# A change to a kernel

A Trainium2 kernel in Tile for eight cores. Each change is traced through the code before it is run; then its result is given, and at the end why.

## The inputs

From the reference program:

~~~python
D_MODEL = 1024
BATCH = 1
SEQ = 1024
DEPTH = 2
CTX_LEN = 256
GRID_W = 64
EPS = 1e-6
MIN_FORGET = 1e-20
D_MIX = D_MODEL
HG_HEADS = 4
HG_DIM = 64
HG_WIDTH = HG_HEADS * HG_DIM
HG_CHUNK = 64
MLA_HEADS = 6
MLA_NOPE = 64
MLA_ROPE = 32
MLA_V = 64
MLA_Q_RANK = 256
MLA_KV_RANK = 128
MLA_WIDTH = MLA_HEADS * MLA_V
NA_HEADS = 6
NA_DIM = 64
NA_WIDTH = NA_HEADS * NA_DIM
NA_WIN_R = 8
NA_WIN_C = 16
HG_IN = 5 * HG_WIDTH
MLA_IN = MLA_Q_RANK + MLA_KV_RANK + MLA_ROPE
NA_IN = 3 * NA_WIDTH
D_IN = HG_IN + MLA_IN + NA_IN
ROPE_BASE = 10000.0
Q_BLOCK = 128
N_EXPERTS = 16
EC_CAPACITY = 2
F_EXPERT = 1024
kernel_name = 'hybrid_hgrn2_mla_natten_ec_dit'
_drawn_inputs = setup_float32
def setup_float32(seed: int = 0) -> dict:
    key = jax.random.key(0)
    ks = jax.random.split(key, 22)
    def nrm(k, shape, scale):
        return jax.random.normal(k, shape, jnp.float32) * scale
    return {
        'x': nrm(ks[0], (BATCH, SEQ, D_MODEL), 1.0),
        'c': nrm(ks[1], (BATCH, D_MODEL), 1.0),
        'ctx': nrm(ks[2], (BATCH, CTX_LEN, D_MODEL), 1.0),
        'c_ctx': nrm(ks[3], (D_MODEL,), 1.0),
        'ada_w': nrm(ks[4], (DEPTH, D_MODEL, 6 * D_MODEL), 0.5 * D_MODEL ** -0.5),
        'ada_b': nrm(ks[5], (DEPTH, 6 * D_MODEL), 0.02),
        'norm_mix_g': 1.0 + nrm(ks[6], (DEPTH, D_MODEL), 0.02),
        'norm_ffn_g': 1.0 + nrm(ks[7], (DEPTH, D_MODEL), 0.02),
        'w_in': nrm(ks[8], (DEPTH, D_MODEL, D_IN), D_MODEL ** -0.5),
        'hgrn_lb_logits': nrm(ks[9], (2, DEPTH, HG_WIDTH), 0.1),
        'hgrn_onorm_g': 1.0 + nrm(ks[10], (DEPTH, HG_DIM), 0.02),
        'mla_qnorm_g': 1.0 + nrm(ks[11], (DEPTH, MLA_Q_RANK), 0.02),
        'mla_w_uq': nrm(ks[12], (DEPTH, MLA_Q_RANK, MLA_HEADS * (MLA_NOPE + MLA_ROPE)), MLA_Q_RANK ** -0.5),
        'mla_kvnorm_g': 1.0 + nrm(ks[13], (DEPTH, MLA_KV_RANK), 0.02),
        'mla_w_ukv': nrm(ks[14], (DEPTH, MLA_KV_RANK, MLA_HEADS * (MLA_NOPE + MLA_V)), MLA_KV_RANK ** -0.5),
        'na_rpb': nrm(ks[15], (DEPTH, NA_HEADS, 2 * NA_WIN_R - 1, 2 * NA_WIN_C - 1), 0.1),
        'w_out': nrm(ks[16], (DEPTH, D_MIX, D_MODEL), D_MIX ** -0.5),
        'router_w': nrm(ks[17], (DEPTH, D_MODEL, N_EXPERTS), D_MODEL ** -0.5),
        'exp_w1': nrm(ks[18], (DEPTH, N_EXPERTS, D_MODEL, F_EXPERT), D_MODEL ** -0.5),
        'exp_w3': nrm(ks[19], (DEPTH, N_EXPERTS, D_MODEL, F_EXPERT), D_MODEL ** -0.5),
        'exp_w2': nrm(ks[20], (DEPTH, N_EXPERTS, F_EXPERT, D_MODEL), F_EXPERT ** -0.5),
        'final_norm_g': 1.0 + nrm(ks[21], (D_MODEL,), 0.02),
    }
def setup_float32(seed=0):
    import zlib
    import numpy as np
    out = dict(_drawn_inputs(seed))
    spreads = {}
    factors = {'ada_b': 2.783,
     'norm_mix_g': 7.059,
     'norm_ffn_g': 5.713,
     'hgrn_lb_logits': 6.769,
     'hgrn_onorm_g': 8.0,
     'mla_qnorm_g': 8.0,
     'mla_kvnorm_g': 8.0,
     'na_rpb': 8.0,
     'final_norm_g': 2.746}
    for name, (base, spread) in spreads.items():
        noise = np.random.default_rng([zlib.crc32(name.encode()), seed]).standard_normal(out[name].shape)
        drawn = base * np.exp(spread * noise) if base else spread * noise
        out[name] = __import__('jax').numpy.asarray(drawn.astype(out[name].dtype))
    for name, factor in factors.items():
        out[name] = (out[name] * factor).astype(out[name].dtype)
    return out
def setup_inputs():
    return {k: jnp.asarray(v).astype(jnp.bfloat16) for k, v in setup_float32(0).items()}
~~~

## The kernel

This version passes the check below. Parts that the changes do not touch are left out, as marked.

~~~python
import numpy as np
import ml_dtypes
import concourse.bass as bass
from concourse import mybir
from concourse.kernels.custom_comms import mesh
BF = mybir.dt.bfloat16
F32 = mybir.dt.float32
HF_ = mybir.dt.float16
I32 = mybir.dt.int32
ALU = mybir.AluOpType
ACT = mybir.ActivationFunctionType
AX = mybir.AxisListType
GROUPS = [list(range(8))]
LEVELS = [64, 32, 16, 8, 4, 2, 1]
EPS = 1e-6
LN8 = float(np.log(8.0))
# ... lines 17 to 20 left out
def input_shard_spec():
    return {
# ... lines 23 to 26 left out
        "exp_w1": (None, SHARD, None, None),
        "exp_w3": (None, SHARD, None, None),
        "exp_w2": (None, SHARD, None, None),
    }
def _tables():
    bf = ml_dtypes.bfloat16
    p = np.arange(128)
    eye = np.eye(128, dtype=np.float32)
    parts = {}
    parts["ident"] = eye
    parts["ones"] = np.ones((128, 128), np.float32)
    parts["rev"] = eye[::-1].copy()
    R = np.zeros((2, 128, 8, 128), np.float32)
    u, t = p[:, None], p[None, :]
    for li, s in enumerate(LEVELS):
# ... lines 42 to 47 left out
    Rc = np.zeros((2, 4, 32, 6, 4, 32), np.float32)
    Rsc = np.zeros((2, 4, 32, 4, 32), np.float32)
    Rs = np.stack([u > t, u < t]).astype(np.float32)
    for h in range(4):
        Rc[:, h, :, :, h, :] = R[:, 0:32, 2:8, 0:32]
        Rc[1, h, :, 5, h, :] = (u >= t)[0:32, 0:32]
        Rsc[:, h, :, h, :] = Rs[:, 0:32, 0:32]
    sm = np.zeros((128, 5, 32), np.float32)
    j, i = (p % 32)[:, None], np.arange(32)[None]
    for li, s in enumerate(LEVELS[3:]):
# ... lines 58 to 65 stand in the diff
    for j in range(2):
        tie[:, j, :] = ((g + 4 * j) * 32 + t)[:, None] < np.arange(256)[None, :]
    parts["tie"] = tie.reshape(128, -1)
    n1 = list(parts)
    for dr in range(2):
        parts[f"R{dr}"] = R[dr].reshape(128, -1)
        parts[f"Rc{dr}"] = Rc[dr].reshape(128, -1)
        parts[f"Rs{dr}"] = Rs[dr]
        parts[f"Rsc{dr}"] = Rsc[dr].reshape(128, -1)
    offs, o = {}, 0
    for k, v in parts.items():
        offs[k] = (o, v.shape[1])
# ... lines 78 to 84 stand in the diff
    for c in range(8):
        a = min(max(c - 2, 0), 3)
        win[c] = (a, 13 + 2 * a - 2 * c)
        x = np.arange(640)
        kr, kc = 2 * a + x // 64, x % 64
# ... lines 90 to 97 left out
    for c in range(8):
        d = p % 32
        inv = 10000.0 ** (-(2.0 * (d % 8)) / 16.0)
        tt = 128 * c + np.arange(128)
# ... lines 102 to 104 left out
        cos = np.concatenate([np.cos(ang), np.ones((128, 32))], 1)
# ... lines 106 to 131 left out
def bc(ap, axis, n):
    a = ap.unsqueeze(axis)
    shp = list(a.shape)
    shp[axis] = n
    return a.to_broadcast(shp)
def kernel(tc, ins, outs, dbg=None):
    nc = tc.nc
    V, S, G, PE, SY = nc.vector, nc.scalar, nc.gpsimd, nc.tensor, nc.sync
# ... lines 140 to 145 left out
    def dump(name, ap, layer=0, want=0):
        if dbg is not None and name in dbg and layer == want:
            SY.dma_start(out=dbg[name][tuple(slice(None) for _ in dbg[name].shape)], in_=ap)
    import contextlib
    es = contextlib.ExitStack()
    with es:
        P = es.enter_context(tc.sbuf_pool(name="persist", bufs=1))
# ... lines 153 to 158 left out
        cf = P.tile([128, cf_np.shape[1]], F32, name="cf")
# ... lines 160 to 170 left out
        S.dma_start(out=rowsA[32:44, :], in_=i_["ada_b"][:, :].rearrange(rr, p=128))
        S.dma_start(out=rowsA[0:16, :], in_=i_["norm_mix_g"][:, :].rearrange(rr, p=128))
        S.dma_start(out=rowsA[16:32, :], in_=i_["norm_ffn_g"][:, :].rearrange(rr, p=128))
        G.dma_start(out=rows[32:40, :], in_=i_["final_norm_g"][:].rearrange("(k p) -> k p", p=128))
        G.dma_start(out=rows[56:60, :], in_=i_["mla_qnorm_g"][:, :].rearrange(rr, p=128))
        G.dma_start(out=rows[60:62, :], in_=i_["mla_kvnorm_g"][:, :])
        for dr in range(2):
            G.dma_start(out=rows[62:70, dr * 64:dr * 64 + 64],
                        in_=i_["hgrn_lb_logits"][dr].rearrange("l (h d) -> (l h) d", d=64))
            G.dma_start(out=rows[70:72, dr * 64:dr * 64 + 64], in_=i_["hgrn_onorm_g"][:, :])
        def cbv(n):
            o, w = offs[n]
            return cb[:, o:o + w]
# ... lines 184 to 190 stand in the diff
        Rscm = [cbv(f"Rsc{d}") for d in range(2)]
# ... lines 192 to 197 stand in the diff
        lbv = P.tile([128, 2, 4], F32, name="lbv")
        gA = P.tile([128, 2, 2, 8, 2], F32, name="gA")
        W = es.enter_context(tc.sbuf_pool(name="weights", bufs=1))
        def hold(t, src):
            SY.dma_start(out=t, in_=src)
        def load_win(pool, l, after=None):
# ... lines 204 to 206 left out
            for nm, pieces in (("C", ((C_NK, 768), (C_CKV, 160))), ("A", ((0, 1024),)), ("B", ((C_G, 512), (C_NQ, 384)))):
                t = pool.tile([128, 8, 1024], BF, name="w_in" + nm, tag="ring", bufs=3)
                o = 0
                for c0, n in pieces:
                    for k in range(0, 8, 4):
                        if after is not None and o == 0 and (k == 4 or not first):
                            V.tensor_copy(t[0:1, k:k + 1, 0:8], after)
                        SY.dma_start(out=t[:, k:k + 4, o:o + n], in_=src[:, k:k + 4, c0:c0 + n])
                        if first and after is not None and k == 4:
# ... lines 216 to 237 left out
            src = i_["w_out"][l].rearrange("(k p) n -> p k n", p=128)
            for k in range(0, 8, 4):
                SY.dma_start(out=t[:, k:k + 4], in_=src[:, k:k + 4])
            return t
# ... lines 242 to 254 stand in the diff
            return t
        def norm_stat(pool, pm, T, rs=None):
            sq = pool.tile([128, 8, 160], BF, name="sq", tag="sq")
            for k in range(0, 8, 2):
                S.activation(sq[:, k:k + 2, 0:T], xT[:, k:k + 2, 0:T], ACT.Square)
                for i in (k, k + 1):
                    PE.matmul(pm[:, 0:T], lhsT=ones, rhs=sq[:, i, 0:T], start=(i == 0), stop=(i == 7))
            rs = pool.tile([128, 160], F32, name="rs", tag="rs") if rs is None else rs
            S.activation(rs[:, 0:T], pm[:, 0:T], ACT.Ln, bias=epst, scale=1.0 / 1024)
            S.activation(rs[:, 0:T], rs[:, 0:T], ACT.Exp, scale=-0.5)
# ... lines 265 to 267 left out
        RR = tc.sbuf_pool(name="ring0", bufs=1, side="right", reuse_waits="tile")
        ring = RR.__enter__()
        sT = P.tile([128, 2, 8], HF_, name="sT")
        def mod_layer(l, aw, Q, pm):
# ... lines 272 to 276 left out
            V.tensor_tensor(ms[:], pm, bc(rT[:, 72 + 6 * l:78 + 6 * l], 2, 2), ALU.add)
            mr = Q.tile([128, 8, 12], F32, name=f"mr{l}")
            mesh.tile_mesh_allgather_device(tc, mr[:], ms[:].rearrange("p a b -> p (a b)"),
                                            "R p f -> S p R f", replica_groups=GROUPS)
            V.tensor_copy(mod[:, l].rearrange("p a b -> p (a b)").rearrange("p (r f) -> p r f", r=8), mr[:])
            V.tensor_scalar(mod[:, l, 40:48, :], mod[:, l, 40:48, :], 16.0, None, ALU.mult)
            for j in range(2):
                gv = rT[:, 16 * j + 8 * l:16 * j + 8 * l + 8]
                V.scalar_tensor_tensor(gA[:, l, j], mod[:, l, 24 * j + 8:24 * j + 16, :], 1.0, bc(gv, 2, 2),
                                       ALU.add, ALU.mult)
            return ms
        with tc.sbuf_pool(name="pro", bufs=1) as Q, tc.psum_pool(name="ps0", bufs=2) as ps:
# ... lines 289 to 368 left out
        for l in range(2):
            cx = l == 0
# ... lines 371 to 375 left out
            with tc.sbuf_pool(name=f"mix{l}", bufs=1, reuse_waits="tile") as X, \
                    tc.sbuf_pool(name=f"mixA{l}", bufs=1, reuse_waits="tile") as A:
                mixT = X.tile([128, 8, 160], HF_, name="mixT")
                r1 = X.tile([128, 8, 1920], HF_, name="r1")
# ... lines 380 to 393 left out
                with tc.psum_pool(name=f"psA{l}", bufs=4, reuse_waits="tile") as ps, \
                        tc.sbuf_pool(name=f"mixN{l}", bufs=1, reuse_waits="tile") as N:
                    def mm(name="mm"):
                        return ps.tile([128, 2, 512], F32, name=name, tag="mm")
                    def mmb(name="mmb", dt=HF_):
                        return ps.tile([128, 2, 1024], dt, name=name, tag="mm")
# ... lines 400 to 423 left out
                    with tc.sbuf_pool(name=f"mixN1{l}", bufs=1, reuse_waits="tile") as N1:
                        hT, hL = norm_mod(N1, ps, N, l, 0, 160)
                    n2 = tc.sbuf_pool(name=f"mixN2{l}", bufs=1, reuse_waits="tile")
# ... lines 427 to 453 left out
                    pc = mm()
# ... lines 455 to 459 left out
                    PE.matmul(pc[:, 1, 0:160], lhsT=ones, rhs=sqc[:], start=True, stop=True)
# ... lines 461 to 464 left out
                    S.activation(rsc[:], pc[:, 1, 0:160], ACT.Ln, bias=epst, scale=1.0 / 128)
                    S.activation(rsc[:], rsc[:], ACT.Exp, scale=-0.5)
                    tk = N.tile([128, 3, 160], F32, name="tk")
                    V.scalar_tensor_tensor(tk[:, 2], pc[:, 0, 0:160], rT[:, 60 + l:61 + l], rsc[:], ALU.mult, ALU.mult)
                    S.copy(s1[:, 1440:1600], tk[:, 2])
                    V.tensor_tensor(s1[:, 1600:1760], tk[:, 2], s1[:, 1440:1600], ALU.subtract)
# ... lines 471 to 473 left out
                    V.tensor_tensor(tk[r96, 0], tk[r96, 0], tk[r96, 1], ALU.add)
                    V.tensor_copy(s1[r96, 1760:1920], tk[r96, 0])
                    V.tensor_tensor(s1[64:96, 1760:1920], tk[64:96, 0], s1[64:96, 1760:1920], ALU.subtract)
                    pk = mm()
# ... lines 478 to 480 left out
                    for e in range(2):
                        own, oth = slice(64 * e, 64 * e + 64), slice(64 - 64 * e, 128 - 64 * e)
                        S.copy(sk[own, :, e], v3(pk[own, 0, 0:480], 3))
                        V.tensor_tensor(sk[oth, :, e], v3(pk[own, 0, 0:480], 3), sk[own, :, e], ALU.subtract)
# ... lines 485 to 491 stand in the diff
                    projt(pz[:, 0, :], 0, 128, hdz)
                    for h in range(4):
                        projt(pz[32 * h:32 * h + 32, 1, 0:128], 128, 160,
                              lambda k: WA[:, k, 512:1024].rearrange("p (r h d) -> p h r d", r=2, h=4)[:, h])
                    zf = pz[:].rearrange("p a b -> p (a b)")[:, 0:640]
                    e_ = N2.tile([128, 640], F32, name="e_", tag="zf", bufs=2)
                    S.activation(e_[:], zf, ACT.Exp, scale=-1.0)
                    V.tensor_scalar(e_[:], e_[:], 1e20, None, ALU.min)
                    L_ = N2.tile([128, 640], F32, name="L_", tag="zf", bufs=2)
                    S.activation(L_[:], e_[:], ACT.Ln, bias=eighth, scale=0.125)
                    sg = N2.tile([128, 640], F32, name="sg", tag="sg")
                    S.activation(sg[:], L_[:], ACT.Exp, bias=mln8, scale=-1.0)
                    kt = N2.tile([128, 640], HF_, name="kt")
                    if l == 0:
                        V.tensor_tensor(kt[:], e_[:], sg[:], ALU.mult)
                        V.tensor_scalar(L_[:], L_[:], LN8, None, ALU.add)
                    else:
# ... lines 509 to 511 left out
                        V.tensor_tensor(sg[:], sg[:], lbf[:, 0], ALU.add)
                        V.tensor_scalar(sg[:], sg[:], 1e-20, 8.0, ALU.max, ALU.mult)
                        S.activation(L_[:], sg[:], ACT.Ln)
                        V.tensor_scalar(L_[:], L_[:], -1.0, LN8, ALU.mult, ALU.add)
                    S.copy(lfp[:, 0], L_[:])
                    V.tensor_tensor(lfp[:, 1], L_[:], lfp[:, 0], ALU.subtract)
                    pi_ = mm()
# ... lines 519 to 588 left out
                    for b in range(2):
                        n = 4 if b == 0 else 2
                        for sw in range(2):
                            for n_, (i, k) in enumerate(ik):
                                lw = (w_uqr if sw == 0 else wsv)[:, k, 128 * b:128 * b + 32 * n]
# ... lines 594 to 681 left out
                with tc.psum_pool(name=f"psB{l}", bufs=1, reuse_waits="tile") as ps, \
                        tc.sbuf_pool(name=f"mixB{l}", bufs=1, side="right", reuse_waits="tile") as X:
# ... lines 684 to 696 left out
                    for li in range(8):
# ... lines 698 to 720 left out
                        for h in range(4):
                            for b in range(128 // bsz):
                                o_ = h * 160 + b * bsz
# ... lines 724 to 728 left out
                            if hasctx:
                                out = c16[32 * h:32 * h + 32, :] if li == 2 else smv[(li - 3) // 3][32 * h:32 * h + 32, (li - 3) % 3, 128:160]
                                o_ = h * 160 + 128
# ... lines 732 to 788 left out
                    with tc.issue_after(lastG.ins):
                        for g in range(4):
                            o_ = 1344 + 32 * g if g < 3 else 1440 + 128
# ... lines 792 to 865 left out
                    sc_, tn_ = {}, {}
# ... lines 867 to 876 left out
                    if cx:
                        for kind in range(2):
                            for b in range(2):
# ... lines 880 to 882 left out
                                for h in hs:
                                    o_ = 32 * (h % 4)
# ... lines 885 to 899 left out
                                if kind == 0:
                                    for h in hs:
                                        pb, g, o_ = 64 * (h % 2), h // 2, 32 * (h % 4)
# ... lines 903 to 906 left out
                                else:
# ... lines 908 to 913 left out
                                    for h in hs:
                                        pb, g, o_ = 64 * (h % 2), h // 2, 32 * (h % 4)
# ... lines 916 to 970 left out
                    for g in range(2):
                        PE.matmul(pr2[:, g * 160:g * 160 + T], lhsT=blk, rhs=sqo[:, g, 0:T], start=True, stop=True)
                    ro = X.tile([128, 2, 160], F32, name="ro")
                    S.activation(ro[:, :, 0:T], v3(pr2[:, 0:320], 2)[:, :, 0:T], ACT.Ln, bias=epst, scale=1.0 / 64)
                    S.activation(ro[:, :, 0:T], ro[:, :, 0:T], ACT.Exp, scale=-0.5)
                    V.tensor_tensor(ro[:, :, 0:T], ro[:, :, 0:T], gsl[:, :, 0:T], ALU.mult)
                    V.scalar_tensor_tensor(mixT[:, 0:2, 0:T], oin[:, :, 0:T], rT[:, 70 + l:71 + l], ro[:, :, 0:T], ALU.mult, ALU.mult)
                    dump("mixT", mixT[:], l)
                    if l == 1:
                        w_out = nxt[2]
                    for d0, nd in ((0, 3), (3, 2), (5, 3)):
                        pw = St() if d0 != 3 else Sn()
                        for i in range(nd):
                            dt_ = d0 + i
                            for k in (2, 3, 4, 5, 6, 7, 0, 1):
                                PE.matmul(pw[:, 512 * i:512 * i + T], lhsT=w_out[:, k, dt_ * 128:(dt_ + 1) * 128], rhs=mixT[:, k, 0:T], start=(k == 2), stop=(k == 1))
                            V.scalar_tensor_tensor(xT[:, dt_, 0:128], pw[:, 512 * i:512 * i + 128], mod[:, l, 16 + dt_, 0:1], xT[:, dt_, 0:128], ALU.mult, ALU.add)
                            if cx:
                                V.scalar_tensor_tensor(xT[:, dt_, 128:160], pw[:, 512 * i + 128:512 * i + 160], mod[:, l, 16 + dt_, 1:2], xT[:, dt_, 128:160], ALU.mult, ALU.add)
                    dump("xmid", xT[:], l)
            RR = tc.sbuf_pool(name=f"ring{l + 1}", bufs=1, side="right", reuse_waits="tile")
            ring = RR.__enter__()
            if l == 0:
                nxt = [None, None, None]
            with tc.sbuf_pool(name=f"moe{l}", bufs=1, reuse_waits="tile") as X, \
                    tc.psum_pool(name=f"psD{l}", bufs=4, reuse_waits="tile") as ps:
                def mm(name="mm"):
                    return ps.tile([128, 2, 512], F32, name=name, tag="mm")
                def mmb(name="mmb", dt=HF_):
                    return ps.tile([128, 2, 1024], dt, name=name, tag="mm")
# ... lines 1001 to 1009 stand in the diff
                    pl = mm()
                    for i, hx in enumerate((hT, hL)):
                        for k in range(8):
                            PE.matmul(pl[:, 0, 0:16], lhsT=hx[:, k, 0:128], rhs=w_r[:, k, :], start=(k == 0 and i == 0), stop=(k == 7 and i == 1))
                    if cx:
                        hc4 = E.tile([128, 2, 8, 128], HF_, name="hc4")
                        for i, hx in enumerate((hT, hL)):
                            G.tensor_copy(hc4[:, i].rearrange("p k (r t) -> p k r t", r=4), bc(hx[:, :, 128:160], 2, 4))
                            for k in range(8):
                                PE.matmul(pl[:, 0, 16:32], lhsT=hc4[:, i, k, :], rhs=w_r[:, k, :], start=(k == 0 and i == 0), stop=(k == 7 and i == 1))
                    ns = 2 if cx else 1
                    aff = E.tile([128, 2, 16], F32, name="aff")
                    if not cx:
                        V.memset(aff[:], 0.0)
                    sa = E.tile([128, 3, 2], F32, name="sa")
                    plv = pl[:, 0, 0:32].rearrange("p (s e) -> p s e", s=2)[:, 0:ns, :]
                    V.tensor_reduce(sa[:, 0, 0:ns], plv, AX.X, ALU.max, negate=True)
                    V.tensor_tensor(aff[:, 0:ns, :], plv, bc(sa[:, 0, 0:ns], 2, 16), ALU.add)
                    S.activation(aff[:, 0:ns, :], aff[:, 0:ns, :], ACT.Exp)
                    V.tensor_reduce(sa[:, 1, 0:ns], aff[:, 0:ns, :], AX.X, ALU.add)
                    V.reciprocal(sa[:, 2, 0:ns], sa[:, 1, 0:ns])
                    V.tensor_tensor(aff[:, 0:ns, :], aff[:, 0:ns, :], bc(sa[:, 2, 0:ns], 2, 16), ALU.mult)
                    ar = E.tile([128, 8, 32], F32, name="ar")
                    mesh.tile_mesh_allgather_device(tc, ar[:], aff[:].rearrange("p a b -> p (a b)"),
                                                    "R p f -> S p R f", replica_groups=GROUPS)
                    ptk = mmb()
                    for k in range(8):
                        PE.transpose(ptk[:, 0, k * 128:(k + 1) * 128], hT[:, k, 0:128], ident)
                        if cx:
                            j = k // 2
                            PE.transpose(ptk[32 * j:32 * j + 32, 1, (k % 2) * 128:(k % 2) * 128 + 128], hT[:, k, 128:160], ident)
                    HF = 1280 if cx else 1024
                    htk = E.tile([128, 1280], HF_, name="htk")
                    S.copy(htk[:, 0:1024], ptk[:, 0, :])
                    if cx:
                        V.tensor_copy(htk[:, 1024:1280], ptk[:, 1, 0:256])
# ... lines 1046 to 1089 stand in the diff
                            for j in range(2):
                                V.tensor_copy(alc[32 * g:32 * g + 32, j, :], arf[32 * g:32 * g + 32, g + 4 * j, bass.ds(vpid * 2 + 16, 2)])
                        alr = E.tile([128, 8, 2], F32, name="alr")
                        V.tensor_copy(alr[:], arf[:, :, bass.ds(vpid * 2 + 16, 2)])
                        bcc = E.tile([128, 2, 256], F32, name="bcc")
                        pb_ = mm()
                        for e in range(2):
# ... lines 1097 to 1103 stand in the diff
                                cc2 = E.tile([128, 2, 256], BF, name="cc2", tag="cc2", bufs=2)
                                V.tensor_scalar(cc2[:, 0], bcc[:, e, :], alc[:, j, e:e + 1], None, ALU.is_lt)
# ... lines 1106 to 1151 stand in the diff
                            for wi in range(2):
# ... lines 1153 to 1160 stand in the diff
                        py = mm()
# ... lines 1162 to 1203 stand in the diff
                                V.scalar_tensor_tensor(xT[:, d0 + i, 128:160], pf[:, 0, i * T + 128:i * T + 160], mod[:, l, 40 + d0 + i, 1:2], xT[:, d0 + i, 128:160], ALU.mult, ALU.add)
                    dump("xend", xT[:], l)
                    if l == 1:
                        rs = norm_stat(L, mm()[:, 0], 128)
                        oT = L.tile([128, 8, 128], BF, name="oT")
# ... lines 1209 to 1211 left out
                        for k in range(8):
                            PE.transpose(pt[:, 0, k * 128:(k + 1) * 128], oT[:, k, :], identb)
                        om = L.tile([128, 1024], BF, name="om")
                        S.copy(om[:], pt[:, 0, :])
                        oa = X.tile([128, 10240], BF, name="oa", tag="A20")
                        oav = oa[:, 0:8192].rearrange("p (r f) -> p r f", r=8)
                        mesh.tile_mesh_allgather_device(tc, oav, om[:], "R p f -> S p R f", replica_groups=GROUPS)
# ... lines 1219 to 1221 left out
~~~

## The check

Each version is built for the chip and then run in the instruction-level simulator with its race detector on. The run must end, and the outputs must be finite and agree with the reference within bounds. A version can fail by a data race, a semaphore race, a deadlock, NaN or inf, wrong values, a read of memory that it has not written, or a refusal by the build. The simulator fills memory that was never written with NaN and refuses most reads of bytes that still belong to an earlier tile. Tile gives a tile its slot at its first write; tiles of one tag take their slots in the order in which the code first writes them, while other ready work may be reordered; a deadlock over slots is found when the kernel is built.

## Change 1, to the kernel above

~~~diff
--- before.py
+++ after.py
@@ -58,8 +58,8 @@
         sm[:, li] = (j // (2 * s) == i // (2 * s)) & (j // s != i // s)
     sm[:, 4] = j == i
     parts["smask"] = sm.reshape(128, -1)
+    parts["irow"] = np.repeat(np.arange(128, dtype=np.float32)[None], 128, 0)
     parts["hsel"] = (p[:, None] // 32 == np.arange(4)[None]).astype(np.float32)
-    parts["tri"] = (p[:, None] < p[None, :]).astype(np.float32)
     parts["blk"] = ((p[:, None] // 64) == (p[None, :] // 64)).astype(np.float32)
     g, t = p // 32, p % 32
     tie = np.zeros((128, 2, 256), np.float32)
@@ -78,7 +78,9 @@
         o += v.shape[1]
     cb = np.concatenate(list(parts.values()), 1).astype(bf)
     cf = np.concatenate([eye, p[:, None].astype(np.float32), np.full((128, 1), EPS, np.float32),
-                         np.full((128, 1), 0.125, np.float32), np.full((128, 1), -LN8, np.float32)], 1)
+                         np.full((128, 1), 0.125, np.float32), np.full((128, 1), -LN8, np.float32),
+                         np.repeat(128.0 * np.arange(8, dtype=np.float32)[None], 128, 0),
+                         (p % 32)[:, None].astype(np.float32)], 1)
     split = offs["R0"][0]
     pcb = np.zeros((8, 128, 640), np.float32)
     win = np.zeros((8, 2), np.int32)
@@ -184,7 +186,7 @@
         identb, ones, rev = cbv("ident"), cbv("ones"), cbv("rev")
         id16 = P.tile([128, 128], HF_, name="id16")
         ident = id16[:]
-        tri, blk, smask, hsel = cbv("tri"), cbv("blk"), cbv("smask"), cbv("hsel")
+        blk, smask, hsel = cbv("blk"), cbv("smask"), cbv("hsel")
         Rm = [cbv(f"R{d}") for d in range(2)]
         Rcm = [cbv(f"Rc{d}") for d in range(2)]
         Rsm = [cbv(f"Rs{d}") for d in range(2)]
@@ -192,6 +194,8 @@
         tie = cbv("tie").rearrange("p (j t) -> p j t", j=2)
         identf, iota, epst = cf[:, 0:128], cf[:, 128:129], cf[:, 129:130]
         eighth, mln8 = cf[:, 130:131], cf[:, 131:132]
+        r128, iota32 = cf[:, 132:140], cf[:, 140:141]
+        irow, lowt = cbv("irow"), Rsm[0]
         xT = P.tile([128, 8, 160], F32, name="xT")
         mod = P.tile([128, 2, 48, 2], F32, name="mod")
         rT = P.tile([128, 84], F32, name="rT")
@@ -242,13 +246,15 @@
         def load_ada(l, after=None):
             t = W.tile([128, 8, 1024], BF, name="aw", tag="w_out")
             if after is not None:
-                hold(t[0:1, 0, 0:8], after)
+                hold(t[0:1, 0:8:4, 0:8], after)
             src = i_["ada_w"][l].rearrange("(k p) n -> p k n", p=128)
             for k in range(0, 8, 4):
                 SY.dma_start(out=t[:, k:k + 4, 0:768], in_=src[:, k:k + 4])
             return t
-        def load_exp(pool, tag, which, l, e, bufs):
+        def load_exp(pool, tag, which, l, e, bufs, after=None):
             t = pool.tile([128, 8, 1024], BF, name=tag, tag=tag, bufs=bufs)
+            if after is not None:
+                hold(t[0:1, 0:8:4, 0:8], after)
             src = i_[which][l, e].rearrange("(k p) n -> p k n", p=128)
             for k in range(0, 8, 4):
                 SY.dma_start(out=t[:, k:k + 4], in_=src[:, k:k + 4])
@@ -485,7 +491,7 @@
                     dump("s1", s1[:], l)
                     mesh.tile_mesh_allgather_device(tc, r1[:], s1[:], "R p f -> S p R f", replica_groups=GROUPS)
                     if l == 0:
-                        aw1 = load_ada(1, r1[0:1, 7, 0:8].bitcast(BF))
+                        aw1 = load_ada(1, r1[0:1, 6:8, 0:8].bitcast(BF))
                         SY.dma_start(out=pcb[:], in_=pcb_d[bass.ds(pid, 1), :, :].rearrange("o p f -> (o p) f"))
                     hdz = lambda k: WA[:, k, 512:1024].rearrange("p (r h d) -> p h r d", r=2, h=4)
                     pz = mm()
@@ -1001,9 +1007,12 @@
                 ew = {}
                 ew[(0, 0)] = load_exp(ring, "ring", "exp_w1", l, 0, 3)
                 ew[(0, 1)] = load_exp(ring, "ring", "exp_w3", l, 0, 3)
-                ew[(0, 2)] = load_exp(ring, "ring", "exp_w2", l, 0, 3)
-                ew[(1, 0)] = load_exp(X, "xm", "exp_w1", l, 1, 1)
-                XT = X.tile([128, 8, 2, 160], HF_, name="XT")
+                XT = [X.tile([128, 8, 160], HF_, name=f"XT{e}") for e in range(2)]
+                gate = [X.tile([128, 2], F32, name=f"gate{e}") for e in range(2)]
+                ohT = [X.tile([128, 1024], BF, name=f"ohT{e}") for e in range(2)]
+                y = [X.tile([128, 1024], HF_, name=f"y{e}") for e in range(2)]
+                yc = [X.tile([128, 1024], HF_, name=f"yc{e}") for e in range(2)] if cx else None
+                ohcT = X.tile([128, 2, 256], BF, name="ohcT") if cx else None
                 with tc.sbuf_pool(name=f"moeE{l}", bufs=1, reuse_waits="tile") as E:
                     hT, hL = norm_mod(E, ps, E, l, 1, T)
                     dump("h2", hT[:], l)
@@ -1046,44 +1055,69 @@
                     hal = X.tile([128, 10240], HF_, name="hal", tag="A20")
                     hal = hal[:, 0:8 * HF].rearrange("p (r f) -> p r f", r=8)
                     mesh.tile_mesh_allgather_device(tc, hal, htk[:, 0:HF], "R p f -> S p R f", replica_groups=GROUPS)
+                    ew[(0, 2)] = load_exp(ring, "ring", "exp_w2", l, 0, 3, hal[0:1, 6:8, 0:8].bitcast(BF))
+                    ew[(1, 0)] = load_exp(X, "xm", "exp_w1", l, 1, 1, hal[0:1, 6:8, 0:8].bitcast(BF))
                     arf = ar[:]
                     al = E.tile([128, 8, 2], F32, name="al")
                     V.tensor_copy(al[:], arf[:, :, bass.ds(vpid * 2, 2)])
-                    tb = E.tile([128, 7168], BF, name="tb")
-                    bcv = tb[:, 0:4096].bitcast(F32).rearrange("p (e t) -> p e t", e=2)
-                    ohT = X.tile([128, 2, 1024], BF, name="ohT")
-                    oh = tb[:, 4096:6144].rearrange("p (e t) -> p e t", e=2)
-                    gate = X.tile([128, 2, 2], F32, name="gate")
+                    bcv = [E.tile([128, 1024], F32, name=f"bcv{e}") for e in range(2)]
+                    oh = [E.tile([128, 1024], BF, name=f"oh{e}") for e in range(2)]
+                    acc = E.tile([128, 2, 2, 8], F32, name="acc")
+                    rk = E.tile([128, 2, 8], F32, name="rk")
+                    a3 = E.tile([128, 2, 8, 3], BF, name="a3")
                     for e in range(2):
                         pb_ = mm()
-                        pbf = pb_[:].rearrange("p a b -> p (a b)")
+                        for j in (1, 0):
+                            for R in range(4 * j, 4 * j + 4):
+                                PE.transpose(pb_[:, j, (R % 4) * 128:(R % 4) * 128 + 128], al[:, R, e:e + 1].to_broadcast([128, 128]), identf)
+                            S.copy(bcv[e][:, 512 * j:512 * j + 512], pb_[:, j, :])
+                    def rank(e):
+                        pcs = mm()[:, 0, 0:8]
+                        cmps = []
                         for R in range(8):
-                            PE.transpose(pbf[:, R * 128:(R + 1) * 128], al[:, R, e:e + 1].to_broadcast([128, 128]), identf)
-                        S.copy(bcv[:, e, :], pbf)
-                    for e in range(2):
-                        prk = mm()
+                            cmp = E.tile([128, 1024 - 128 * R], BF, name="cmp", tag=f"cmp{R}", bufs=1)
+                            cmps.append(cmp)
+                            eqd = E.tile([128, 128], BF, name="eqd", tag="eqd", bufs=2)
+                            sc_ = al[:, R, e:e + 1]
+                            V.tensor_scalar(cmp[:], bcv[e][:, 128 * R:], sc_, 0.0, ALU.is_gt, ALU.add, accum_out=acc[:, e, 0, R:R + 1])
+                            V.scalar_tensor_tensor(eqd[:], bcv[e][:, 128 * R:128 * R + 128], sc_, lowt, ALU.is_equal, ALU.mult,
+                                                   accum_out=acc[:, e, 1, R:R + 1])
+                            for r in range(R + 1 if R < 7 else 0):
+                                PE.matmul(pcs[:, R + 1:R + 2], lhsT=cmps[r][:, (R + 1 - r) * 128:(R + 2 - r) * 128], rhs=ones[:, 0:1],
+                                          start=(r == 0), stop=(r == R))
+                        r_ = rk[:, e, :]
+                        V.tensor_tensor(acc[:, e, 1, :], acc[:, e, 1, :], r128, ALU.add)
+                        V.tensor_tensor(r_, acc[:, e, 0, :], acc[:, e, 1, :], ALU.add)
+                        V.tensor_tensor(r_[:, 1:8], r_[:, 1:8], pcs[:, 1:8], ALU.subtract)
                         for R in range(8):
-                            cmp = E.tile([128, 1024], BF, name="cmp", tag="cmp", bufs=3)
-                            eqd = E.tile([128, 128], BF, name="eqd", tag="eqd", bufs=3)
-                            sc_ = al[:, R, e:e + 1]
-                            c1 = 128 * (R + 1)
-                            V.tensor_scalar(cmp[:, 0:c1], bcv[:, e, 0:c1], sc_, None, ALU.is_lt)
-                            if R < 7:
-                                V.tensor_scalar(cmp[:, c1:], bcv[:, e, c1:], sc_, None, ALU.is_le)
-                            V.scalar_tensor_tensor(eqd[:], bcv[:, e, 128 * R:c1], sc_, tri, ALU.is_equal, ALU.mult)
-                            for j in range(2):
-                                PE.matmul(prk[:, j, :], lhsT=ones, rhs=cmp[:, j * 512:(j + 1) * 512], start=(R == 0), stop=False, skip_group_check=True)
-                            PE.matmul(prk[:, R // 4, (R % 4) * 128:(R % 4) * 128 + 128], lhsT=ones, rhs=eqd[:], start=False, stop=(R == 7), skip_group_check=True)
-                        V.tensor_scalar(ohT[:, e, :], prk[:].rearrange("p a b -> p (a b)"), iota, None, ALU.is_equal)
+                            V.tensor_scalar(oh[e][:, R * 128:(R + 1) * 128], irow, r_[:, R:R + 1], None, ALU.is_equal)
+                    def dispatch(e):
+                        for dp in range(4):
+                            pd = mm()
+                            for i in range(2):
+                                d_ = 2 * dp + i
+                                for R in range(8):
+                                    PE.matmul(pd[:, i, 0:128], lhsT=hal[:, R, d_ * 128:(d_ + 1) * 128], rhs=oh[e][:, R * 128:(R + 1) * 128],
+                                              start=(R == 0), stop=(R == 7))
+                            eng = S.copy if e == 0 or dp % 2 else V.tensor_copy
+                            eng(XT[e][:, 2 * dp:2 * dp + 2, 0:128], pd[:, :, 0:128])
+                    def slots(e):
                         po2 = mmb(dt=BF)
                         for R in range(8):
-                            PE.transpose(po2[:, 0, R * 128:(R + 1) * 128], ohT[:, e, R * 128:(R + 1) * 128], identb)
-                        S.copy(oh[:, e, :] if e == 0 else tb[:, 6144:7168], po2[:, 0, :])
-                        gj = E.tile([128, 1024], BF, name="gj", tag="cmp", bufs=3)
-                        V.scalar_tensor_tensor(gj[:], ohT[:, e, :], 4.0, bcv[:, e, :], ALU.mult, ALU.mult, accum_out=gate[:, e, 0:1])
-                    oh0 = tb[:, 4096:5120]
-                    oh1 = tb[:, 6144:7168]
-                    dump("ohT", ohT[:], l)
+                            PE.transpose(po2[:, 0, R * 128:(R + 1) * 128], oh[e][:, R * 128:(R + 1) * 128], identb)
+                        S.copy(ohT[e][:], po2[:, 0, :])
+                        pg_ = mm()[:, 0, 0:3]
+                        for R in range(8):
+                            PE.matmul(pg_, lhsT=oh[e][:, R * 128:(R + 1) * 128], rhs=a3[:, e, R, :], start=(R == 0), stop=(R == 7))
+                        V.tensor_reduce(gate[e][:, 0:1], pg_, AX.X, ALU.add)
+                    rank(0)
+                    dispatch(0)
+                    a4 = E.tile([128, 2, 8], F32, name="a4")
+                    V.tensor_scalar(a4[:], al[:].rearrange("p r e -> p e r"), 4.0, None, ALU.mult)
+                    for i in range(3):
+                        V.tensor_copy(a3[:, :, :, i], a4[:])
+                        if i < 2:
+                            V.tensor_tensor(a4[:], a4[:], a3[:, :, :, i], ALU.subtract)
                     if cx:
                         alc = E.tile([128, 2, 2], F32, name="alc")
                         for g in range(4):
@@ -1097,7 +1131,6 @@
                             for R in range(8):
                                 PE.transpose(pb_[:, 0, e * 256 + R * 32:e * 256 + R * 32 + 32], alr[0:32, R, e:e + 1].to_broadcast([32, 128]), identf[0:32, 0:32])
                         S.copy(bcc[:].rearrange("p a b -> p (a b)"), pb_[:, 0, :])
-                        ohcT = X.tile([32, 2, 256], BF, name="ohcT")
                         prk = mm()
                         for e in range(2):
                             for j in range(2):
@@ -1106,46 +1139,38 @@
                                 V.scalar_tensor_tensor(cc2[:, 1], bcc[:, e, :], alc[:, j, e:e + 1], tie[:, j, :], ALU.is_equal, ALU.mult)
                                 for i in range(2):
                                     PE.matmul(prk[:, e, 0:256], lhsT=ones, rhs=cc2[:, i], start=(j == 0 and i == 0), stop=(j == 1 and i == 1))
-                            V.tensor_scalar(ohcT[:, e, :], prk[0:32, e, 0:256], iota[0:32], None, ALU.is_equal)
-                            gj = E.tile([128, 1024], BF, name="gj", tag="cmp", bufs=3)
-                            V.scalar_tensor_tensor(gj[0:32, 0:256], ohcT[:, e, :], 4.0, bcc[0:32, e, :], ALU.mult, ALU.mult, accum_out=gate[0:32, e, 1:2])
+                            V.tensor_scalar(ohcT[:, e, :], prk[:, e, 0:256], iota32, None, ALU.is_equal)
                         ohc = X.tile([128, 8, 2, 32], BF, name="ohc")
                         po2 = mmb(dt=BF)
                         oc4 = E.tile([32, 2, 8, 128], BF, name="oc4")
                         for e in range(2):
-                            G.tensor_copy(oc4[:, e].rearrange("p r (a t) -> p r a t", a=4), bc(ohcT[:, e, :].rearrange("p (r t) -> p r t", r=8), 2, 4))
+                            G.tensor_copy(oc4[:, e].rearrange("p r (a t) -> p r a t", a=4), bc(ohcT[0:32, e, :].rearrange("p (r t) -> p r t", r=8), 2, 4))
                             for R in range(8):
                                 PE.transpose(po2[:, 0, (R * 2 + e) * 32:(R * 2 + e) * 32 + 32], oc4[:, e, R, :], identb[0:32, 0:32])
                         S.copy(ohc[:].rearrange("p a b c -> p (a b c)"), po2[:, 0, 0:512])
-                    for dp in range(4):
-                        pd = mm()
-                        for i in range(2):
-                            d_ = 2 * dp + i
-                            for R in range(8):
-                                lw = hal[:, R, d_ * 128:(d_ + 1) * 128]
-                                PE.matmul(pd[:, i, 0:128], lhsT=lw, rhs=oh0[:, R * 128:(R + 1) * 128], start=(R == 0), stop=False, skip_group_check=True)
-                                PE.matmul(pd[:, i, 128:256], lhsT=lw, rhs=oh1[:, R * 128:(R + 1) * 128], start=False, stop=(R == 7), skip_group_check=True)
-                            if cx:
-                                j = d_ // 2
-                                for R in range(8):
-                                    PE.matmul(pd[:, i, 256:320], lhsT=hal[32 * j:32 * j + 32, R, 1024 + (d_ % 2) * 128:1024 + (d_ % 2) * 128 + 128],
-                                              rhs=ohc[32 * j:32 * j + 32, R].rearrange("p a b -> p (a b)"), start=False, stop=(R == 7),
+                        pdc = mm()
+                        for R in range(8):
+                            for i in range(2):
+                                for j in range(4):
+                                    d_ = 2 * j + i
+                                    PE.matmul(pdc[:, 0, d_ * 64:d_ * 64 + 64], lhsT=hal[32 * j:32 * j + 32, R, 1024 + i * 128:1152 + i * 128],
+                                              rhs=ohc[32 * j:32 * j + 32, R].rearrange("p a b -> p (a b)"), start=(R == 0 and d_ == 0), stop=(R == 7),
                                               tile_position=(32 * j, 0), skip_group_check=True)
-                        for i in range(2):
-                            d_ = 2 * dp + i
-                            eng = V.tensor_copy if i == 0 else S.copy
-                            eng(XT[:, d_, :, 0:128], pd[:, i, 0:256].rearrange("p (e s) -> p e s", e=2))
-                            if cx:
-                                eng(XT[:, d_, :, 128:160], pd[:, i, 256:320].rearrange("p (e s) -> p e s", e=2))
-                    dump("XT", XT[:], l)
-                with tc.sbuf_pool(name=f"moeL{l}", bufs=1, reuse_waits="tile") as L:
-                    y = L.tile([128, 2, 1024], HF_, name="y")
-                    yc = L.tile([32, 2, 1024], HF_, name="yc")
+                        for e in range(2):
+                            S.copy(XT[e][:, :, 128:160], pdc[:, 0, :].rearrange("p (d e s) -> p d e s", d=8, e=2)[:, :, e])
+                        for e in range(2):
+                            gj = E.tile([128, 256], BF, name="gj", tag="gj")
+                            V.scalar_tensor_tensor(gj[:], ohcT[:, e, :], 4.0, bcc[:, e, :], ALU.mult, ALU.mult, accum_out=gate[e][:, 1:2])
+                    rank(1)
+                    slots(0)
+                    dispatch(1)
+                    slots(1)
+                    dump("XT", XT[0][:], l)
                     for e in range(2):
                         if e == 1:
                             ew[(1, 1)] = load_exp(ring, "ring", "exp_w3", l, 1, 3)
                             ew[(1, 2)] = load_exp(ring, "ring", "exp_w2", l, 1, 3)
-                        Ht = L.tile([128, 8, 160], HF_, name="Ht", tag="Ht", bufs=2)
+                        Ht = X.tile([128, 8, 160], HF_, name="Ht", tag="Ht", bufs=2)
                         for f0 in range(0, 8, 3):
                             nf = min(3, 8 - f0)
                             pau = mm()
@@ -1153,8 +1178,8 @@
                                 for f in range(nf):
                                     for k in range(8):
                                         PE.matmul(pau[:, wi, f * 160:f * 160 + T], lhsT=ew[(e, wi)][:, k, (f0 + f) * 128:(f0 + f + 1) * 128],
-                                                  rhs=XT[:, k, e, 0:T], start=(k == 0), stop=(k == 7))
-                            sl = L.tile([128, 3, 160], HF_, name="sl", tag="sl", bufs=2)
+                                                  rhs=XT[e][:, k, 0:T], start=(k == 0), stop=(k == 7))
+                            sl = X.tile([128, 3, 160], HF_, name="sl", tag="sl", bufs=2)
                             vv = lambda i: pau[:, i, 0:480].rearrange("p (a b) -> p a b", a=3)[:, 0:nf, 0:T]
                             S.activation(sl[:, 0:nf, 0:T], vv(0), ACT.Silu)
                             V.scalar_tensor_tensor(Ht[:, f0:f0 + nf, 0:T], vv(1), 1.0 / 64, sl[:, 0:nf, 0:T], ALU.mult, ALU.mult)
@@ -1162,42 +1187,50 @@
                         for f in range(8):
                             for j in range(2):
                                 PE.matmul(py[:, j, :], lhsT=Ht[:, f, 0:128], rhs=ew[(e, 2)][:, f, j * 512:(j + 1) * 512], start=(f == 0), stop=(f == 7))
-                        S.activation(y[:, e, :], py[:].rearrange("p a b -> p (a b)"), ACT.Copy, scale=gate[:, e, 0:1])
+                        S.activation(y[e][:], py[:].rearrange("p a b -> p (a b)"), ACT.Copy, scale=gate[e][:, 0:1])
                         if cx:
                             pyc = mm()
-                            for f in range(8):
+                            for hf in range(2):
                                 for j in range(2):
-                                    PE.matmul(pyc[0:32, j, :], lhsT=Ht[:, f, 128:160], rhs=ew[(e, 2)][:, f, j * 512:(j + 1) * 512], start=(f == 0), stop=(f == 7))
-                            V.tensor_scalar(yc[:, e, :], pyc[0:32].rearrange("p a b -> p (a b)"), gate[0:32, e, 1:2], None, ALU.mult)
-                    dump("y", y[:], l)
+                                    for g in range(4):
+                                        f = 4 * hf + g
+                                        PE.matmul(pyc[32 * g:32 * g + 32, j, :], lhsT=Ht[:, f, 128:160], rhs=ew[(e, 2)][:, f, j * 512:(j + 1) * 512],
+                                                  start=(hf == 0), stop=(hf == 1), tile_position=(0, 32 * g), skip_group_check=True)
+                            V.tensor_scalar(yc[e][:], pyc[:].rearrange("p a b -> p (a b)"), gate[e][:, 1:2], None, ALU.mult)
+                with tc.sbuf_pool(name=f"moeL{l}", bufs=1, reuse_waits="tile") as L:
                     tc.keep_in_program_order(S.preload_act_table_set("natural_log_exp_and_others"))
                     if l == 0:
                         win_t = load_win(ring, 1)
                         nxt[1] = load_wsmall(1)
                         nxt[2] = load_wout(1)
                     sb_ = X.tile([128, 10240], HF_, name="sb_", tag="A20")
-                    sb4 = sb_[:, 0:8 * 8 * T].rearrange("p (s d t) -> p s d t", s=8, d=8)
-                    for d_ in range(8):
-                        pp = mm()
-                        for j in range(2):
-                            for e in range(2):
-                                PE.matmul(pp[:, j, :], lhsT=y[:, e, d_ * 128:(d_ + 1) * 128], rhs=ohT[:, e, j * 512:(j + 1) * 512], start=(e == 0), stop=(e == 1))
-                        eng = V.tensor_copy if d_ % 2 == 0 else S.copy
-                        eng(sb4[:, :, d_, 0:128], pp[:].rearrange("p a (s t) -> p (a s) t", s=4))
-                        if cx:
+                    rb_ = L.tile([128, 10240], HF_, name="rb_")
+                    NB = 4 * T
+                    for hf in range(2):
+                        sh_, rh_ = sb_[:, hf * 8 * NB:(hf + 1) * 8 * NB], rb_[:, hf * 8 * NB:(hf + 1) * 8 * NB]
+                        sb4 = sh_.rearrange("p (s d t) -> p s d t", s=8, d=4)
+                        for i in range(4):
+                            d_ = 4 * hf + i
                             pp = mm()
-                            for e in range(2):
-                                PE.matmul(pp[:, 0, 0:256], lhsT=yc[:, e, d_ * 128:(d_ + 1) * 128], rhs=ohcT[:, e, :], start=(e == 0), stop=(e == 1))
-                            eng(sb4[:, :, d_, 128:160], pp[:, 0, 0:256].rearrange("p (s t) -> p s t", s=8))
-                    rb_ = L.tile([128, 10240], HF_, name="rb_")
-                    NB = 8 * T
-                    mesh.tile_mesh_alltoall_device(tc, rb_[:, 0:8 * NB].rearrange("p (r f) -> p r f", r=8),
-                                                   sb_[:, 0:8 * NB].rearrange("p (r f) -> p r f", r=8), replica_groups=GROUPS)
-                    for d0 in range(0, 8, 3):
-                        nd = min(3, 8 - d0)
+                            for j in range(2):
+                                for e in range(2):
+                                    PE.matmul(pp[:, j, :], lhsT=y[e][:, d_ * 128:(d_ + 1) * 128], rhs=ohT[e][:, j * 512:(j + 1) * 512], start=(e == 0), stop=(e == 1))
+                            for j, eng in enumerate((V.tensor_copy, S.copy)):
+                                eng(sb4[:, 4 * j:4 * j + 4, i, 0:128], pp[:, j, :].rearrange("p (s t) -> p s t", s=4))
+                            if cx:
+                                pp = mm()
+                                for e in range(2):
+                                    PE.matmul(pp[:, 0, 0:256], lhsT=yc[e][:, d_ * 128:(d_ + 1) * 128], rhs=ohcT[:, e, :], start=(e == 0), stop=(e == 1))
+                                eng = S.copy if i % 2 else V.tensor_copy
+                                eng(sb4[:, :, i, 128:160], pp[:, 0, 0:256].rearrange("p (s t) -> p s t", s=8))
+                        mesh.tile_mesh_alltoall_device(tc, rh_.rearrange("p (r f) -> p r f", r=8),
+                                                       sh_.rearrange("p (r f) -> p r f", r=8), replica_groups=GROUPS)
+                    nd = 2 if cx else 4
+                    for d0 in range(0, 8, nd):
                         pf = mm()
+                        o_ = (d0 // 4) * 8 * NB + (d0 % 4) * T
                         for R in range(8):
-                            PE.matmul(pf[:, 0, 0:nd * T], lhsT=ident, rhs=rb_[:, R * NB + d0 * T:R * NB + (d0 + nd) * T], start=(R == 0), stop=(R == 7))
+                            PE.matmul(pf[:, 0, 0:nd * T], lhsT=ident, rhs=rb_[:, R * NB + o_:R * NB + o_ + nd * T], start=(R == 0), stop=(R == 7))
                         for i in range(nd):
                             V.scalar_tensor_tensor(xT[:, d0 + i, 0:128], pf[:, 0, i * T:i * T + 128], mod[:, l, 40 + d0 + i, 0:1], xT[:, d0 + i, 0:128], ALU.mult, ALU.add)
                             if cx:
~~~

### Trace

1. The hunks, in order.
- Constants: `irow` (width 128) replaces `tri` (width 128) in `cb`; `cf` grows from 132 to 141 columns, read as `r128` (132:140) and `iota32` (140:141). `lowt` is `Rsm[0]`.
- Loads: `hold` writes `t[0:1, 0:8:4, 0:8]`; `load_exp` gains `after`; `load_ada` receives `r1[0:1, 6:8, 0:8]`.
- Expert tiles: `XT`, `gate`, `ohT`, `y`, `yc` become per-expert tiles in X; `ohcT` has 128 partitions. `ew[(0, 2)]` and `ew[(1, 0)]` load after `hal`.
- Routing: `rank`, `dispatch`, `slots`; tags `cmp0` to `cmp7`, `eqd`; PSUM tag `mm`.
- Context: `iota32` one-hot; `pdc`, one PSUM bank, four row tiles; `gj`.
- Expert loop: `Ht` and `sl` move to X; `pyc` uses four column tiles.
- Combine: two half all-to-alls over `sb_` and `rb_`; `pf` in groups of 2 or 4.

2. Constants. `irow` holds 0..127, exact in bf16, and later offsets keep their values. 128+1+1+1+1 = 132, then 8, then 1: slices 132:140 and 140:141 match, and the `cf` tile takes its width from `cf_np.shape[1]`. `Rs[0]` is `u > t`, so `lowt[p, t]` is 1 for t < p. Closed.

3. Do the holds order both loads? `0:8:4` names k = 0 and k = 4, one row in each half that `for k in range(0, 8, 4)` writes. Both loads therefore follow the hold. The source `6:8` gives [1,2,8], equal to the destination, and fp16 to bf16 bitcast keeps two bytes. The expert weights' ring writes are (0,0), (0,1), (0,2), then (1,1), (1,2) after expert 0's reads, in three slots; code order equals slot order. No cycle appears.

4. Is the rank right? For block R, `cmp` covers columns from 128R and accumulates how many exceed the token's value. `eqd` counts equal values at lower index inside the block. For earlier blocks, R=0 issues `cmps[0][:, 128:256]` into column 1; R=3 issues r=0..3 into column 4, from `cmps[0][:, 512:640]` down to `cmps[3][:, 128:256]`; R=6 fills column 7, ending with `cmps[6][:, 128:256]`, exactly its width of 256. Each product counts earlier tokens that are smaller, so 128R minus it counts those greater or equal. `r128` supplies 128R. Column 0 is unwritten, but only `pcs[:, 1:8]` is read.

5. Can a `start` in `pcs` destroy another open column? Column 2's `start` comes after column 1 is finished, and each group ends before the next begins in code. Same-bank TensorE writes in one tile keep queue order. The bit clearing leaves data, so finished columns survive. Closed. The single-buffer `cmp{R}` tags are refilled by `rank(1)` only after rank 0's matmuls, which precede it in code.

6. Dispatch and gate. `oh[e]` is token by slot; `pd[:, i, 0:128]` uses one bank per i, with one complete group each. `XT[e][:, 2dp:2dp+2, 0:128]` covers d = 0..7. `a3` is written before `slots(0)`: `a4` is 4·al split into three bf16 parts, and the [128,3] product reduced along X is the old 4·gate. `po2` is bf16 for bf16 transposes. Closed.

7. Context one-hot. `prk` has equal rows on all partitions, so `ohcT` with p%32 is four copies. `bcc` is written on 128 partitions, so `gate[e][:, 1:2]` is too. `pyc` group g sums f = g and f = 4+g; the combine contracts over 128 partitions and adds the four groups. The output slices `pyc[32 * g:32 * g + 32, j, :]`, which `tile_position=(0, 32 * g)` matches, lie in separate quadrants of one bank, and the Trainium skill's PSUM page lets different column tiles share a bank. `start` at hf=0 clears only its own quadrant. Closed.

8. Now `pdc`. For R=0, i=0 the issue is j=0,1,2,3 with K rows 0-31, 32-63, 64-95, 96-127, `tile_position=(32 * j, 0)`, writing columns 0:64, 128:192, 256:320, 384:448 of `pdc[:, 0, :]`. With i=1 come 64:128 up to 448:512. R=3 and R=7 repeat it. The one `start` (R=0, d_=0) is first, later columns find clear bits and overwrite, so sequential sums would be right. 8·64 = 512 fp32 is exactly one bank.

9. Can these matmuls write that bank together? Each has M=128, so all four quadrants are written from each row tile. The Trainium skill's TensorE page says matmuls on distinct row groups run concurrently, starting about 4 ns apart. Its PSUM page says different row tiles may not access one PSUM bank at once, software must order them, and two such writes of one tiling mode into one bank × quadrant raise `PSUM_COLLISION`, at four or more columns. Here N is 64.

10. Does anything order them to completion? They are all TensorE instructions into one tile. Tile gives two TensorE instructions only queue order, which is stated not to suffice across row tiles. Disjoint columns do not help, since the conflict is by bank × quadrant. No other engine's instruction stands between successive j. The removed code issued all R for a single j per bank, `j = d_ // 2` with the pair sharing it, after 128-row matmuls that use every row group. The new inner `for j in range(4)` is what puts different row tiles side by side. This follows to a bank conflict.

11. Remaining places. `sb4` half hf lies at hf·32T; with T=160, 0 and 5120, ending at 10240. `pf` reads R·4T + (d0//4)·32T + (d0%4)·T, matching that layout; nd·T is 320 or 512. `sb_` takes `hal`'s slot after its dispatch reads. X gains y, yc, Ht and sl, about 15 KiB, now live beside E; the whole total cannot be formed because pools are left out.

12. Weighing: values, slots and shapes close. The one fault found is in layer 0, where `cx` holds: `pdc` receives adjacent matmuls from four row tiles in one bank and the same quadrants. It is certain in the issue order; whether the check models row-tile concurrency is the remaining doubt, together with the unformed space sum. The forecast is a PSUM bank conflict at `pdc`.

Verdict before the run: it fails with a data race (chance of passing: 42 in 100).

### Result

The version failed with a data race.

~~~text
concourse.bass_interp.WorkerRaceCondition: Worker process crashed during simulation: 1 (exit code 1), 2 (exit code 1), 3 (exit code 1), 4 (exit code 1), 5 (exit code 1), 6 (exit code 1), 7 (exit code 1), 8 (exit code 1)
Worker 1 raised bass_rust.PsumBankConflict: PSUM bank conflict (core 0): PE WRITE(mm_2674) and the earlier PE WRITE(mm_2674) both use PSUM bank 2, partitions 0-31, and nothing orders them: the earlier instruction is PE instruction #3016 and engine PE is only synchronized with PE instructions through #3014. PSUM collision: two Tensor Engine matmuls from different row tiles (stationary operands at SBUF partitions 0 and 32, tiling mode 32x128) write the same PSUM bank quadrant (partitions 0-127 and 0-127) without ordering. The PE array runs different row tiles of one tiling mode concurrently; on  [cut]
Prior Instruction I-2675 :  PE Matmult wait:S[Activation_88]>=121 out=[dt.float32@mm_2674_set:[[1024, 128], [1, 64]]] in=[dt.bfloat16@ohc_2652_set:[[512, 32], [1, 64]], dt.float16@hal_2402_set+1024:[[10240, 32], [1, 128]]] start_tensor_calc=True stop_tensor_calc=False tile_size=(32, 128) tile_position=(0, 0) ldweights=False  layer=timed_kernel
Current Instruction I-2676 :  PE Matmult out=[dt.float32@mm_2674_set+128:[[1024, 128], [1, 64]]] in=[dt.bfloat16@ohc_2652_set+16384:[[512, 32], [1, 64]], dt.float16@hal_2402_set+328704:[[10240, 32], [1, 128]]] start_tensor_calc=False stop_tensor_calc=False tile_size=(32, 128) tile_position=(32, 0) ldweights=False  layer=timed_kernel
Prior Instruction Traceback:
File "kernel.py", line 1156, in kernel
PE.matmul(pdc[:, 0, d_ * 64:d_ * 64 + 64], lhsT=hal[32 * j:32 * j + 32, R, 1024 + i * 128:1152 + i * 128],
Fi
~~~

## Trying a fix

Steps 8 to 10 found this: the `pdc` matmuls for j = 0 and j = 1 are I-2675 at `tile_position` (0, 0) and I-2676 at (32, 0), both writing `mm_2674` in bank 2, quadrants 0-127. A repair needs one bank per row tile j: two `mm` tiles of two banks, keeping the loop order.

~~~diff
--- before.py
+++ after.py
@@ -1149,14 +1149,15 @@
                                 PE.transpose(po2[:, 0, (R * 2 + e) * 32:(R * 2 + e) * 32 + 32], oc4[:, e, R, :], identb[0:32, 0:32])
                         S.copy(ohc[:].rearrange("p a b c -> p (a b c)"), po2[:, 0, 0:512])
-                        pdc = mm()
+                        pdc = [mm() for _ in range(2)]
                         for R in range(8):
                             for i in range(2):
                                 for j in range(4):
-                                    d_ = 2 * j + i
-                                    PE.matmul(pdc[:, 0, d_ * 64:d_ * 64 + 64], lhsT=hal[32 * j:32 * j + 32, R, 1024 + i * 128:1152 + i * 128],
-                                              rhs=ohc[32 * j:32 * j + 32, R].rearrange("p a b -> p (a b)"), start=(R == 0 and d_ == 0), stop=(R == 7),
+                                    PE.matmul(pdc[j // 2][:, j % 2, i * 64:i * 64 + 64], lhsT=hal[32 * j:32 * j + 32, R, 1024 + i * 128:1152 + i * 128],
+                                              rhs=ohc[32 * j:32 * j + 32, R].rearrange("p a b -> p (a b)"), start=(R == 0 and i == 0), stop=(R == 7),
                                               tile_position=(32 * j, 0), skip_group_check=True)
                         for e in range(2):
-                            S.copy(XT[e][:, :, 128:160], pdc[:, 0, :].rearrange("p (d e s) -> p d e s", d=8, e=2)[:, :, e])
+                            for q in range(2):
+                                S.copy(XT[e][:, 4 * q:4 * q + 4, 128:160].rearrange("p (a i) s -> p a i s", a=2),
+                                       pdc[q][:, :, 0:128].rearrange("p a (i e s) -> p a i e s", i=2, e=2)[:, :, :, e])
                         for e in range(2):
                             gj = E.tile([128, 256], BF, name="gj", tag="gj")
~~~

Each bank now receives one row tile only, and its single `start` at R = 0, i = 0 leaves the i = 1 columns to overwrite and then add. The copies map d = 4q + 2a + i. Two `mm` tiles use four of the eight banks, and earlier ones are released by their copies, so no slot cycle is expected. The later column tiles of `pyc`, the space already accepted by the build, and the two half exchanges remain as smaller risks. Chance of passing: 77 in 100.

The patched version passed the check.

The run confirms that, with one bank for each row tile, the whole version passes; the patched version was not run on a chip. The patch cures the fault and keeps the packed order with `j` innermost. It gives up one more two-bank `mm` tile and needs four copies instead of two. The try's "quadrants 0-127" should read partitions 0-127, which are four quadrants. Its "needs one bank per row tile" is too strong: the rule also allows one bank where a later row tile's write is ordered after the completion of the earlier one's. The printed code shows no other place to mend.

## Why change 1 failed

The rule comes from the Trainium skill's PSUM page: different row tiles of one tiling mode may not write one bank × quadrant together, and software must order them. Before the change, each `pd[:, i]` bank received the context matmuls of one row tile only (`j = d_ // 2`), beside full-row matmuls. A chip would be harmed: the same page measures error 1004 at four or more fp32 columns, and each matmul here writes 64.

The trace in hindsight. Steps 8 to 10 decided it, and they hold.

One false detail, harmless. Step 2: "later offsets keep their values". `irow` stands before `hsel` and `tri` stood after it, so `hsel` moves up by 128 columns; `blk` and what follows keep their offsets. `cbv` looks up by name.

The doubt in step 12 about whether the check models row-tile concurrency is settled by the message. The unformed space sum is settled too, because the simulator ran and the patched version passed. The column tiles of `pyc` in step 7 stay unchanged in the patched version.

To carry over. When several small-K matmuls of one tiling mode with different `tile_position` rows are packed into one PSUM tile, check that row tiles which write the same quadrants use different banks, or that a later row tile's write is ordered after the completion of the earlier one's: disjoint columns and TensorE queue order do not keep different row tiles of one tiling mode apart.
